# A change to a kernel

A Trainium2 kernel in Tile for eight cores. Each change is traced through the code before it is run; then its result is given, and at the end why.

## The inputs

From the reference program:

~~~python
D_MODEL = 1024
BATCH = 1
SEQ = 512
DEPTH = 2
GRID_W = 64
CTX_LEN = 256
D_MIX = D_MODEL
N_GROUPS_MIX = 4
GROUP_W = D_MIX // N_GROUPS_MIX
D_FF = 4 * D_MODEL
NORM_EPS = 1e-6
GN_EPS = 1e-5
CONV_K = 31
CONV_NORM_GROUPS = 4
RW_HEAD = 64
RW_HEADS = GROUP_W // RW_HEAD
RW_DECAY_LORA = 64
RW_A_LORA = 64
RW_GATE_LORA = 128
RW_LNX_EPS = 64e-5
POOL_WINDOWS = (2, 4, 8, 16)
POOL_CH = GROUP_W // len(POOL_WINDOWS)
MLA_HEADS = 4
MLA_NOPE = 64
MLA_ROPE = 32
MLA_V = 64
MLA_Q_RANK = 256
MLA_KV_RANK = 128
ROPE_BASE = 10000.0
Q_BLOCK = 128
N_CONV_IN = 2 * GROUP_W
N_POOL_IN = GROUP_W
N_Q_IN = MLA_Q_RANK
N_RW_IN = 3 * GROUP_W + RW_GATE_LORA + 2 * RW_DECAY_LORA + 2 * RW_A_LORA
N_KV_IN = MLA_KV_RANK + MLA_ROPE
OFF_POOL = N_CONV_IN
OFF_Q = OFF_POOL + N_POOL_IN
OFF_RW = OFF_Q + N_Q_IN
OFF_KV = OFF_RW + N_RW_IN
P_IN = OFF_KV + N_KV_IN
RW_R = 0
RW_K = GROUP_W
RW_V = 2 * GROUP_W
RW_G = 3 * GROUP_W
RW_W = RW_G + RW_GATE_LORA
RW_A = RW_W + 2 * RW_DECAY_LORA
~~~

The reference program's inputs, by name, type and shape, before any split over the cores:

~~~text
x: bfloat16 [1, 512, 1024]
c: bfloat16 [1, 1024]
ctx: bfloat16 [1, 256, 1024]
c_ctx: bfloat16 [1024]
ada_w: bfloat16 [2, 1024, 6144]
ada_b: bfloat16 [2, 6144]
norm1_g: bfloat16 [2, 1024]
norm2_g: bfloat16 [2, 1024]
w_in: bfloat16 [2, 1024, 2336]
w_out: bfloat16 [2, 1024, 1024]
conv_dw: bfloat16 [2, 31, 256]
conv_db: bfloat16 [2, 256]
conv_gn_g: bfloat16 [2, 256]
conv_gn_b: bfloat16 [2, 256]
conv_pw: bfloat16 [2, 256, 256]
pool_w: bfloat16 [2, 4, 64, 64]
pool_scale: bfloat16 [2, 256]
rw_mu_prev: bfloat16 [2, 1152]
rw_mu_next: bfloat16 [2, 1152]
rw_w0: bfloat16 [2, 2, 256]
rw_w2: bfloat16 [2, 2, 64, 256]
rw_a0: bfloat16 [2, 2, 256]
rw_a2: bfloat16 [2, 2, 64, 256]
rw_g2: bfloat16 [2, 128, 256]
rw_kk: bfloat16 [2, 256]
rw_ka: bfloat16 [2, 256]
rw_rk: bfloat16 [2, 4, 64]
rw_lnx_g: bfloat16 [2, 256]
rw_lnx_b: bfloat16 [2, 256]
mla_qn_g: bfloat16 [2, 256]
mla_wuq: bfloat16 [2, 256, 384]
mla_kvn_g: bfloat16 [2, 128]
mla_wukv: bfloat16 [2, 128, 512]
mlp_w1: bfloat16 [2, 1024, 4096]
mlp_w2: bfloat16 [2, 4096, 1024]
final_g: bfloat16 [1024]
~~~

## The kernel

This version passes the check below. Parts that the changes do not touch are left out, as marked.

~~~python
import contextlib
import numpy as np
import ml_dtypes
import concourse.bass as bass
from concourse import mybir
F = mybir.ActivationFunctionType
A = mybir.AluOpType
AX = mybir.AxisListType
BF = mybir.dt.bfloat16
F32 = mybir.dt.float32
G8 = [list(range(8))]
ALL8 = ("core_a", "core_b", "hbm")
HD = ("core_a", "core_b")
CDEC = 0.5 * float(np.exp(-0.5))
def input_shard_spec():
    return {
        "x": (None, ALL8, None),
        "ctx": (None, ALL8, None),
        "ada_w": (None, None, ALL8),
        "ada_b": (None, ALL8),
        "mlp_w1": (None, None, ALL8),
        "mlp_w2": (None, ALL8, None),
# ... lines 23 to 30 left out
def host_tables():
# ... lines 32 to 64 left out
    return cb.astype(ml_dtypes.bfloat16), cf
def bc(ap, axis, n):
    a = ap.unsqueeze(axis)
    shp = list(a.shape)
    shp[axis] = n
    return a.broadcast_to(shp)
def kernel(tc, ins, outs):
    nc = tc.nc
    V, S, P, T, DQ = nc.vector, nc.scalar, nc.gpsimd, nc.tensor, nc.sync
# ... lines 74 to 79 left out
    QS = [slice(0, 64), slice(64, 128)]
    MAN = {mybir.EngineType.PE, mybir.EngineType.DVE, mybir.EngineType.Activation, mybir.EngineType.Pool}
    MAN2 = {mybir.EngineType.PE, mybir.EngineType.DVE, mybir.EngineType.Activation}
    SYNC = mybir.DependencyInfo(mybir.DependencyClass.Sync, mybir.DependencyReason.DATA)
    hd64 = (pid // 2) * 64
    d64 = (pid % 2) * 64
    with tc.sbuf_pool(name="sb", bufs=1) as sb, tc.psum_pool(name="pA", bufs=4) as pA, \
            tc.psum_pool(name="pB", bufs=2) as pB, tc.psum_pool(name="pC", bufs=2) as pC:
        def st(name, shape, dt=BF, tag=None):
            return sb.tile(list(shape), dt, name=name, tag=tag or name)
        def pa(dt=F32):
            return pA.tile([128, 512 if dt == F32 else 1024], dt, tag="a", name="psa")
        def pb(dt=F32):
            return pB.tile([128, 512 if dt == F32 else 1024], dt, tag="b", name="psb")
        def pc(dt=F32):
            return pC.tile([128, 512 if dt == F32 else 1024], dt, tag="c", name="psc")
        def mm(out, lhsT, rhs, start=True, stop=True):
            return T.matmul(out, lhsT, rhs, start=start, stop=stop, skip_group_check=True)
        def tr(out, in_, ident):
            return T.transpose(out, in_, ident)
        def act(out, in_, f, **k):
            return S.activation(out, in_, f, **k)
        def tt(out, a, b, op, eng=None):
            return (eng or V).tensor_tensor(out=out, in0=a, in1=b, op=op)
        def ts(out, a, s1, s2, op0, op1=A.bypass, eng=None):
            return (eng or V).tensor_scalar(out, a, s1, s2, op0, op1)
        def stt(out, a, s, b, op0, op1):
            return V.scalar_tensor_tensor(out=out, in0=a, scalar=s, in1=b, op0=op0, op1=op1)
        def exchange(pairs):
            with tc.collective(replica_groups=G8, shared_outs=[o for o, _, _ in pairs], sems=1) as cc:
                (recv,) = cc.sems
                inc = 0
                for o, i, k in pairs:
                    inc += cc.remote_dma_broadcast_einops(o, i, remote_sem=recv, **k)
                cc.wait_inc(recv, inc, acquire=[o for o, _, _ in pairs])
# ... lines 115 to 120 left out
        RA = st("prowA", [32, 2, 128])
# ... lines 122 to 136 left out
        TRI = cb[:, 0:128]
# ... lines 138 to 166 left out
        def load_params():
            R = st("prow", [85, 2, 128])
# ... lines 169 to 197 left out
        def load_in(l, dep=None, part=0):
            if part != 2:
                W = {}
            wi = ins["w_in"][l].rearrange("(k p) c -> p k c", p=128)
            if part != 2:
                W["rwg"] = st("w_rwg", [128, 8, 1152])
            else:
                W = W0
            for k in ((0, 2, 4, 6), (0,), (2, 4, 6))[part]:
                later(dep, W["rwg"][:, k:k + 2, :], wi[:, k:k + 2, 1024:2176])
            if part == 1:
                return W
            W["qkv"] = st("w_qkv", [128, 8, 416])
            later(dep, W["qkv"][:, :, 0:256], wi[:, :, 768:1024])
            later(dep, W["qkv"][:, :, 256:416], wi[:, :, 2176:2336])
            return W
        def later(dep, out, in_):
            d = DQ.dma_start(out=out, in_=in_)
            if dep is not None:
                tc.add_manual_dep(d.ins, dep.ins.name, SYNC, reason="weights behind the exchange")
# ... lines 218 to 224 left out
        W0 = load_in(0, None, 1)
        parM = st("parM", [128, 24], F32)
        pars = st("par", [128, 2, 85], F32)
        SW = {}
# ... lines 229 to 235 left out
        SEG = ((0, 0, 64), (1, 64, 96))
        def load_poolw():
            for g in range(4):
                o = 64 * (g % 2)
                DQ.dma_start(out=SW["poolw"][o:o + 64, :, g // 2, o:o + 64], in_=ins["pool_w"][:, g].rearrange("l p c -> p l c"))
        def conv_diags(l, eng):
            cvd = st("cvd", [128, 62, 64])
            for j in range(0, 62, 16):
                n = min(16, 62 - j)
                tt(cvd[:, j:j + n, :], bc(I2, 1, n), bc(pars[:, l, j:j + n], 2, 64), A.mult, eng=eng)
            return cvd
        def load_cp(l, W):
            wi = ins["w_in"][l].rearrange("(k p) c -> p k c", p=128)
            W["cp"] = st("w_cp", [128, 8, 768], tag="big2")
            for k in range(0, 8, 4):
                DQ.dma_start(out=W["cp"][:, k:k + 4, :], in_=wi[:, k:k + 4, 0:768])
        def load_mix(l, W, dep):
            W["wukv"] = st("wukv", [128, 512])
            later(dep, W["wukv"][:], ins["mla_wukv"][l])
            W["wuq"] = st("wuq", [128, 2, 384])
            later(dep, W["wuq"][:], ins["mla_wuq"][l].rearrange("(k p) c -> p k c", p=128))
            W["g2"] = st("g2", [128, 256])
            later(dep, W["g2"][:], ins["rw_g2"][l])
            W["pw"] = st("pw", [128, 2, 256])
            later(dep, W["pw"][:], ins["conv_pw"][l].rearrange("(k p) c -> p k c", p=128))
        def load_out(l, W, dep):
            W["out"] = st("w_out", [128, 8, 1024])
            wo = ins["w_out"][l].rearrange("(k p) c -> p k c", p=128)
            for k in range(0, 8, 2):
                later(dep, W["out"][:, k:k + 2, :], wo[:, k:k + 2, :])
        def load_mlp(l, W, dep):
            W["w1"] = st("w1", [128, 8, 512])
            w1 = ins["mlp_w1"][l].rearrange("(k p) c -> p k c", p=128)
            W["w2"] = st("w2", [128, 4, 1024])
            w2 = ins["mlp_w2"][l].rearrange("(k p) c -> p k c", p=128)
            for k in range(2):
                later(dep, W["w1"][:, 4 * k:4 * k + 4, :], w1[:, 4 * k:4 * k + 4, :])
            for k in range(2):
                later(dep, W["w2"][:, 2 * k:2 * k + 2, :], w2[:, 2 * k:2 * k + 2, :])
        mines = {}
        def ada(l):
            if l == 0:
                aw = aw0
# ... lines 279 to 299 left out
        def gap():
            if gaps:
                gaps.pop(0)()
        def rms_rep(n, pool=pa, a=0):
            sq = st("sq", [128, 8, 96])
            act(sq[:, :, 0:n], x[:, :, a:a + n], F.Square)
# ... lines 306 to 319 left out
        def norm_mod(dst, pieces, gmi, m6, jb, n, done, lo=None, split=False):
            engs = {0: V, 1: P}
            xg = st("xg", [128, 8, 96], F32, tag="YB")
            def pre(segs):
                for s, a, b in segs:
                    tt(xg[:, :, a:b], x[:, :, a:b], bc(gmi[:, :, s], 2, b - a), A.mult, eng=engs[s])
            if not split:
                pre([sg for sg in SEG if sg[1] < n])
                R = rms_rep(n)
            for i, pc in enumerate(pieces):
                if split:
                    pre(pc)
                    a0 = pc[0][1]
                    R = rms_rep(pc[0][2] - a0, pa, a0)
# ... lines 334 to 344 left out
        def resid(po, m0, nm, a0, pc, m6, jg, rt, eng=None):
            for s, a, b in pc:
                t = rt[:, m0:m0 + nm, a:b]
                tt(t, po[:, :, a - a0:b - a0], bc(m6[:, jg, m0:m0 + nm, s], 2, b - a), A.mult)
            for s, a, b in pc:
                xs = x[:, m0:m0 + nm, a:b]
                last = tt(xs, xs, rt[:, m0:m0 + nm, a:b], A.add, eng=eng)
            return last
        def layer(l, W, m6, gm, hooks):
            NT = 96 if l == 0 else 64
            HT = NT // 2
# ... lines 356 to 358 left out
            NB = 3 if l == 0 else 2
            dgs = [st(f"dgs{g}", [128, 3, 64]) for g in range(3)]
            def mk_dgs(g):
                c0 = st(f"c0_{g}", [128, 1], F32)
                tt(c0[:], muc(g, 0), muc(g, 1), A.add)
                ts(c0[:], c0[:], -1.0, 1.0, A.mult, A.add)
                for s, col in ((0, muc(g, 0)), (1, c0[:]), (2, muc(g, 1))):
                    if g == 2:
                        ts(dgs[g][:, s, :], I2, col, hmask, A.mult, A.mult)
                    else:
                        ts(dgs[g][:, s, :], I2, col, None, A.mult)
            hooks["start"](mk_dgs)
            h = st("h", [128, 8, 96])
            hlo = st("hlo", [128, 8, 96], tag="Z1")
            hlast = norm_mod(lambda a, b: h[:, :, a:b], [[sg] for sg in SEG] if l else [SEG], gm[:, 0], m6, 0, 96, lambda i: None, hlo, split=bool(l))
            hooks["normed"](hlast, mk_dgs)
            wr = W["rwg"]
            wrk = wr[:, :, 0:512].rearrange("p k (a h c) -> p k h a c", a=2, h=4)
            wwa = wr[:, :, 896:1152].rearrange("p k (a d c) -> p k d a c", a=2, d=2)
            def fm(ps, j, w):
                for k in range(8):
                    wk = w(k)
                    if len(wk.shape) == 2:
                        mm(ps[:, 96 * j:96 * j + 96], wk, h[:, k, :], start=(k == 0), stop=(k == 7))
                    else:
                        for a in range(2):
                            mm(ps[64 * a:64 * a + 64, 96 * j:96 * j + 96], wk[:, a], h[:, k, :], start=(k == 0), stop=(k == 7))
# ... lines 386 to 388 left out
            with tc.manual_schedule(engines=MAN):
                p1, p2 = pa(), pa()
                for d in range(2):
                    fm(p1, d, lambda k: wwa[:, k, d])
                for hh in range(3):
                    fm(p1, 2 + hh, lambda k: wrk[:, k, hh])
                t3 = lambda p, a, b: p[:, 96 * a:96 * b].rearrange("p (a t) -> p a t", t=96)
                S.copy(sv[:, :, :, 0, :], bc(t3(p1, 0, 2), 1, 4))
                V.tensor_copy(sv[:, 0:3, :, 1, :], bc(t3(p1, 2, 5), 2, 2))
                fm(p2, 0, lambda k: wrk[:, k, 3])
                for a in range(2):
                    fm(p2, 1 + a, lambda k: wr[:, k, 512 + 128 * a:640 + 128 * a])
                S.copy(sv[:, 3, :, 1, :], bc(p2[:, 0:96], 1, 2))
                V.tensor_copy(src[:, 2, 0:4, :], bc(p2[:, 96:192], 1, 4))
                S.copy(src[:, 2, 4:8, :], bc(p2[:, 192:288], 1, 4))
                exchange([(pb3[:, m, a:b].rearrange("p (R t) -> p R t", R=8), src[:, m, :, c:d], dict(rearrange="R p S t -> S p R t"))
                          for m in range(3) for a, b, c, d in ((258, 770, 0, 64), (1, 257, 64, 96))])
                pq = pb()
# ... lines 407 to 410 left out
                for j in range(4):
                    fm(p3_, (2, 3, 0, 1)[j], lambda k: W["cp"][:, k, 128 * (2, 3, 0, 1)[j]:128 * (2, 3, 0, 1)[j] + 128])
            ms_ = tc.manual_schedule(engines=MAN)
            ms_.__enter__()
            ss2 = st("ss2", [96, 2], F32)
            scr = st("scr", [96, 256], tag="kkr")
            act(scr[:], pq[0:96, 0:256], F.Square, accum_out=ss2[:, 0:1])
            scr2 = st("scr2", [96, 128], tag="sqk")
            act(scr2[:], pq[0:96, 256:384], F.Square, accum_out=ss2[:, 1:2])
            ssv = st("ssv", [96, 2], F32)
            ts(ssv[:, 0:1], ss2[:, 0:1], 1.0 / 256, 1e-6, A.mult, A.add)
            ts(ssv[:, 1:2], ss2[:, 1:2], 1.0 / 128, 1e-6, A.mult, A.add)
            rs2 = st("rs2", [96, 2], F32)
            tt(rs2[:], ssv[:], mhalf[0:96, 0:2], A.pow, eng=P)
            def rope(dst, src, nh, n, tmpname, eng=V):
                t1 = st(tmpname + "a", [96, nh, 32], F32)
                t2 = st(tmpname + "b", [96, nh, 32], F32)
                tt(t1[0:n], src, bc(cosT[0:n], 1, nh), A.mult, eng=eng)
                for a in range(2):
                    for j in range(2):
                        o, q_ = 16 * a + 8 * j, 16 * a + 8 * (1 - j)
                        tt(t2[0:n, :, o:o + 8], src[:, :, q_:q_ + 8], bc(sinT[0:n, o:o + 8], 1, nh), A.mult, eng=eng)
                tt(dst, t1[0:n], t2[0:n], A.add, eng=eng)
            def stack(dst, src, lo_at, eng=V):
                hi = [j for j in range(3) if j != lo_at]
                for j in hi:
                    eng.tensor_copy(dst[:, :, j, :], src)
                tt(dst[:, :, lo_at, :], src, dst[:, :, hi[0], :], A.subtract, eng=eng)
            kv = {}
            def kv_thread():
# ... lines 441 to 445 left out
                qkn = st("qkn", [96, 384], F32)
                ts(qkn[:, 0:256], pq[0:96, 0:256], rs2[:, 0:1], None, A.mult)
                ts(qkn[:, 256:384], pq[0:96, 256:384], rs2[:, 1:2], None, A.mult)
                pt = pb()
                for i in range(3):
                    tr(pt[:, 96 * i:96 * i + 96], qkn[:, 128 * i:128 * i + 128], identf[0:96, 0:96])
                QN = st("QN", [128, 3, 2, 96])
                yield
                qg = st("qg", [128, 3, 96], F32, tag="s2")
                tt(qg[:], pt[:, 0:288].rearrange("p (i t) -> p i t", t=96), bc(par[:, 70:73], 2, 96), A.mult)
                S.copy(QN[:, :, 0, :], qg[:])
                tt(QN[:, :, 1, :], qg[:], QN[:, :, 0, :], A.subtract, eng=P)
                yield
                pt = pb(BF)
# ... lines 460 to 468 left out
                krT = st("krT", [96, 8, 96])
                exchange([(ckv[:], QN[:, 2], dict(repeat="R p a t -> S p R a t")),
                          (krT[:], krm[:], dict(repeat="R p t -> S p R t")),
                          (ckt[:], ctm[:], dict(repeat="R p t -> S p R t"))])
                kv["t"] = QN, ckv, ckt, krT
            def own_thread():
                tcg = st("tcg", [128, 192], F32)
                act(tcg[:], p3_[:, 192:384], F.Tanh, scale=0.5)
                stt(own[:, 0:2, :].rearrange("p a t -> p (a t)"), tcg[:], 1.0, p3_[:, 0:192], A.add, A.mult)
                yield
                p4_ = pc()
                for a in range(2):
                    fm(p4_, a, lambda k: W["cp"][:, k, 512 + 128 * a:640 + 128 * a])
                fm(p4_, 2, lambda k: wr[:, k, 768:896])
                S.copy(own[:, 2:5, :].rearrange("p a t -> p (a t)"), p4_[:, 0:288])
                exchange([(Eall[:, 1:9], own[:], dict(repeat="R p f t -> S p R f t"))])
            def groupnorm(src_ps, eps, nm):
                s6 = st(nm + "s6", [96, 4, 6], F32)
                mv = st(nm + "mv", [96, 4, 2], F32)
                for g in range(4):
                    V.bn_stats(s6[0:NT, g, :], src_ps[:, 64 * g:64 * g + 64])
                for g in range(4):
                    V.bn_aggr(mv[0:NT, g, :], s6[0:NT, g, :])
                ve = st(nm + "ve", [96, 4], F32)
                ts(ve[0:NT], mv[0:NT, :, 1], eps, None, A.add)
                rs = st(nm + "rs", [96, 4], F32)
                tt(rs[0:NT], ve[0:NT], mhalf[0:NT, 0:4], A.pow, eng=P)
                yield
                xh = st(nm + "xh", [96, 256])
                for g in range(4):
                    ts(xh[0:NT, 64 * g:64 * g + 64], src_ps[:, 64 * g:64 * g + 64], mv[0:NT, g, 0:1], rs[0:NT, g:g + 1], A.subtract, A.mult)
                return xh
            yd = {}
            u5 = st("u5", [128, 5, 3, 62])
            up = u5[:, 2:4]
            pgs = u5[:, 4]
            uc = u5[:, 0:2]
            def pool_thread():
                def nslot(s, a):
                    return Eall[:, bass.ds(pid + s, 1), :, a:a + 15].rearrange("p o f t -> p (o f) t")
                P.tensor_copy(u5[:, :, 0, 15:62], own[:, :, 0:47])
                P.tensor_copy(u5[:, :, 1, 0:47], own[:, :, 17:64])
                P.tensor_copy(u5[:, :, 0, 0:15], nslot(0, 49))
                P.tensor_copy(u5[:, :, 1, 47:62], nslot(2, 0))
                if NB == 3:
                    P.tensor_copy(u5[:, :, 2, 15:47], own[:, :, 64:96])
                    P.tensor_copy(u5[:, :, 2, 0:15], nslot(0, 81))
                    P.tensor_copy(u5[:, :, 2, 47:62], nslot(2, 64))
                yield
                s2 = st("s2", [128, 2, 3, 62], F32)
                s4 = st("s4", [128, 2, 3, 62], F32, tag="sq")
                s8 = st("s8", [128, 3, 62], F32, tag="s8")
                win = st("win", [128, 2, 3, 32], F32)
                for a in range(2):
                    tt(s2[:, a, 0:NB, 1:62], up[:, a, 0:NB, 0:61], up[:, a, 0:NB, 1:62], A.add, eng=P)
# ... lines 524 to 532 left out
                for a in range(2):
                    iv = invc[:, a, 0:NT].rearrange("p (b t) -> p b t", t=32)
                    tt(win[:, a, 0:NB], win[:, a, 0:NB], iv, A.mult, eng=P)
                    tt(dl[:, a, 0:NB], win[:, a, 0:NB], up[:, a, 0:NB, 15:47], A.subtract, eng=P)
                yield
                pp = pa()
                for a in range(2):
                    mm(pp[:, 96 * a:96 * a + NT], W["poolw"][:, a, :], dl[:, a, 0:NB].rearrange("p b t -> p (b t)"))
                for a in range(2):
                    act(ypl[:, a, 0:NT], pp[:, 96 * a:96 * a + NT], F.Copy, scale=par[:, 68 + a:69 + a])
                yd["ypl"] = ypl
                yield
                cg = st("cg", [128, 1], F32)
                tt(cg[:], muc(3, 0), muc(3, 1), A.add)
                ts(cg[:], cg[:], -1.0, 1.0, A.mult, A.add)
                zg = st("zg", [128, 3, 32], F32)
                ts(zg[:, 0:NB], pgs[:, 0:NB, 15:47], cg[:], None, A.mult)
                stt(zg[:, 0:NB], pgs[:, 0:NB, 14:46], muc(3, 0), zg[:, 0:NB], A.mult, A.add)
                stt(zg[:, 0:NB], pgs[:, 0:NB, 16:48], muc(3, 1), zg[:, 0:NB], A.mult, A.add)
                tg = st("tg", [128, 96], F32)
                act(tg[:, 0:NT], zg[:, 0:NB].rearrange("p b t -> p (b t)"), F.Tanh, scale=0.5)
                yield
                sgt = st("sgt", [128, 96])
                ts(sgt[:, 0:NT], tg[:, 0:NT], 0.5, 0.5, A.mult, A.add)
                yield
                pgt = pa()
# ... lines 559 to 563 left out
            def conv_thread():
# ... lines 565 to 569 left out
                            mm(pcv[q, 96 * a:96 * a + NT], hooks["cvd"][q, 2 * j + a, :], uc[q, a, 0:NB, j:j + 32], start=(j == 0), stop=(j == 30))
                        if j % 6 == 5:
                            yield
                for a in range(2):
                    act(cv[:, a, 0:NT], pcv[:, 96 * a:96 * a + NT], F.Identity, scale=0.5, bias=par[:, 62 + a:63 + a])
                yd["cv"] = True
                yield
                pt = pa(BF)
                for a in range(2):
                    tr(pt[0:NT, 128 * a:128 * a + 128], cv[:, a, 0:NT], ident[:])
                yield
                xh = yield from groupnorm(pt[0:NT, 0:256], 1e-5, "cg_")
                yield
                pt2 = pa(BF)
                for a in range(2):
                    tr(pt2[:, 96 * a:96 * a + NT], xh[0:NT, 128 * a:128 * a + 128], ident[0:NT, 0:NT])
                gh = st("gh", [128, 4], F32)
                ts(gh[:], par[:, 64:68], 0.5, None, A.mult)
                yield
                zc = st("zc", [128, 2, 96], F32)
                tcv = st("tcv", [128, 2, 96], F32)
                scv = st("scv", [128, 2, 96])
                for a in range(2):
                    o = pt2[:, 96 * a:96 * a + NT]
                    act(zc[:, a, 0:NT], o, F.Identity, scale=gh[:, a:a + 1], bias=gh[:, 2 + a:3 + a])
                    act(tcv[:, a, 0:NT], o, F.Tanh, scale=gh[:, a:a + 1], bias=gh[:, 2 + a:3 + a])
                    stt(scv[:, a, 0:NT], tcv[:, a, 0:NT], 1.0, zc[:, a, 0:NT], A.add, A.mult)
                yield
                ycv = st("ycv", [128, 2, 96])
                for m in range(2):
                    pcv = pa()
                    for a in range(2):
                        mm(pcv[:, 0:NT], W["pw"][:, a, 128 * m:128 * m + 128], scv[:, a, 0:NT], start=(a == 0), stop=(a == 1))
                    S.copy(ycv[:, m, 0:NT], pcv[:, 0:NT])
                yd["ycv"] = ycv
            def att_thread():
                QN, ckv, ckt, krT = kv["t"]
                sc = 96.0 ** -0.5
                wq4 = W["wuq"][:].rearrange("p k (h c) -> p k h c", h=4)
                wkv4 = W["wukv"][:].rearrange("p (h two v) -> p h two v", h=4, two=2)
                pt = pb(BF)
                for hh in range(4):
                    o = 64 * (hh % 2)
                    tr(pt[o:o + 64, 128 * (hh // 2):128 * (hh // 2) + 128], wkv4[:, hh, 0, :], ident[:])
                wukT = st("wukT", [128, 2, 128])
                S.copy(wukT[:].rearrange("p a c -> p (a c)"), pt[:, 0:256])
                def hilo(dst, ps, direct=False):
                    if direct:
                        S.copy(dst[0], ps)
                        tt(dst[1], ps, dst[0], A.subtract)
                        return
                    f = st("hlf", [128, 2, 96], F32, tag="tcg")
                    S.copy(f[:, :, 0:NT], ps)
                    S.copy(dst[0], f[:, :, 0:NT])
                    tt(dst[1], f[:, :, 0:NT], dst[0], A.subtract, eng=P)
                yield
                pqn = pb()
# ... lines 627 to 654 left out
                qrf = st("qrf", [96, 4, 32], F32)
                qrs = st("qrs", [96, 4, 32], F32, tag="sq")
                S.copy(qrs[0:NT], pqr[0:NT, 0:128].rearrange("p (h c) -> p h c", h=4))
                rope(qrf[0:NT], qrs[0:NT], 4, NT, "qr", P)
# ... lines 659 to 666 left out
                PT = st("PT", [96, 8, 384], tag="hid")
                def score(dst, n_, hh, t0, t1, r0, r1, k0, k1):
                    a, b = ((qab[:, 0, hh, t0:t1], ckv[:, r0:r1, 0, k0:k1]), (qab[:, 1, hh, t0:t1], ckv[:, r0:r1, 0, k0:k1]),
                            (qab[:, 0, hh, t0:t1], ckv[:, r0:r1, 1, k0:k1]), (qrT[:, hh, t0:t1], krT[:, r0:r1, k0:k1]))[n_]
                    return mm(dst, a, b, start=(n_ == 0), stop=(n_ == 3))
                def softmax(parts, name, pr):
# ... lines 673 to 677 left out
                    if len(parts) == 2:
                        tt(mx[:, 0:1], mx[:, 0:1], mx[:, 1:2], A.max)
                    ts(mx[:, 2:3], mx[:, 0:1], -sc, None, A.mult)
                    for i, (ps, d) in enumerate(parts):
                        act(d, ps.rearrange("p (r t) -> p r t", r=d.shape[1]), F.Exp, scale=sc, bias=mx[:, 2:3], accum_out=sm[:, i:i + 1])
                        yield
                    if len(parts) == 2:
                        tt(sm[:, 0:1], sm[:, 0:1], sm[:, 1:2], A.add)
                    V.reciprocal(sm[:, 2:3], sm[:, 0:1])
                    return sm[:, 2:3]
                def flip(pr, o, pool):
                    pt = pool(BF)
                    for r in range(8):
                        tr(pt[0:96, 128 * r:128 * r + 128], pr[:, r, :], ident[:])
                    V.tensor_copy(PT[:, :, o:o + 128], pt[0:96, :].rearrange("p (r t) -> p r t", r=8))
# ... lines 693 to 695 left out
                yd["yat"] = yat
                def out_rows(pool, c, n, inv, put):
                    pol = pool()
                    for r in range(8):
                        mm(pol[:, 0:128], ckt[:, r, :], PT[:, r, 128 * c:128 * c + 128], start=(r == 0), stop=(r == 7))
                    S.copy(ol[:, 128 * c:128 * c + 128], pol[:, 0:128])
                    yield
                    po = pool()
                    for i in range(128 // n):
                        mm(po[n * i:n * i + n, 0:64], ol[:, 128 * c + n * i:128 * c + n * i + n], wkv4[:, i if n == 32 else 2 * c + i, 1, :])
                    act(yt[:, c, :], po[:, 0:64], F.Copy, scale=inv)
                    yield
                    put(pool(BF))
                def pair(hp, sp, pool):
                    s1, s2 = sp(), sp()
# ... lines 711 to 716 left out
                    pr = sb.tile([128, 8, 96], BF, name="pr", tag="pr", bufs=2)
                    inv = yield from softmax([(s1[:, 0:384], pr[:, 0:4, :]), (s2[:, 0:384], pr[:, 4:8, :])], f"l{hp}", pr)
                    flip(pr, 128 * hp, pool)
                    yield
                    def put(pt):
                        for e in range(2):
                            q = slice(64 * e, 64 * e + 64)
                            tr(pt[q, 0:64], yt[q, hp, :], ident[q, q])
                        S.copy(yat[:, hp, 0:64], pt[:, 0:64])
                    yield from out_rows(pool, hp, 64, inv, put)
                def context(pool):
                    s1 = pool()
# ... lines 729 to 732 left out
                    prc = sb.tile([128, 8, 96], BF, name="pr", tag="pr", bufs=2)
# ... lines 734 to 737 left out
                    def put(pt):
                        tr(pt[0:64, 0:128], yt[:, 2, :], ident[:])
                        for e in range(2):
                            S.copy(yat[64 * e:64 * e + 64, :, 64:96], pt[0:64, 0:128].rearrange("p (h e t) -> p h e t", e=2, t=32)[:, :, e, :])
# ... lines 742 to 746 left out
            def runs(r, g, o, n):
                if o + 128 * n <= 771:
                    return pb3[r, g, o:o + 128 * n].rearrange("q (i u) -> q i u", u=128)[:, :, 0:64]
                return pb3[r, g, o - 64:o - 64 + 128 * n].rearrange("q (i u) -> q i u", u=128)[:, :, 64:128]
            def shift2(g):
                z = [pa(), pa()]
                for i0, n, o in ((0, 2, 0), (2, 4, 257)):
                    for t in range(3):
                        for p in range(2):
                            for r in range(2):
                                mm(z[r][QS[p], 64 * i0:64 * i0 + 64 * n], dgs[g][QS[r], t, :], runs(QS[r], g, o + 64 * p + t, n), start=(t == 0), stop=(t == 2))
                return z
            lo = slice(64, 128)
            DM, DC = 0, 0
# ... lines 761 to 763 left out
            BV = st("BV", [128, 12, 64])
# ... lines 765 to 817 left out
            EC = st("EC", [64, 6, 2], F32)
            ECf = st("ECf", [64, 12], F32)
            ECb = st("ECb", [64, 12], F32)
            YB = st("YB", [64, 2, 12, 64])
            threads = dict(kv=kv_thread(), own=own_thread(), pool=pool_thread(), conv=conv_thread(), att=att_thread(), val=value_thread())
            if hooks["mixed"]:
                threads["ada"] = hooks["mixed"]()
            def fill(nm, n=1):
                if nm not in threads:
                    return
                for _ in range(n):
                    if next(threads[nm], 0) == 0:
                        return
# ... lines 831 to 868 left out
            for hh in range(2):
# ... lines 870 to 873 left out
                plv = pl[:, 0:384].rearrange("p (i c) -> p i c", c=128)
                act(Ein[:, 3 * hh:3 * hh + 3, :], plv[:, :, 0:64], F.Exp, scale=-1.0)
                act(Eis[:, 3 * hh:3 * hh + 3, :], plv, F.Exp)
            D2 = st("D2", [128, 6], F32)
            ts(D2[:], ssk[:, 0:6], 1e-24, None, A.max)
            V.reciprocal(D2[:], D2[:])
            dD = st("dD", [128, 6, 64])
            tt(dD[:], bc(I2, 1, 6), bc(D2[:], 2, 64), A.mult)
            fill("kv", 2)
            pD = pa()
            for q in QS:
                mm(pD[q, 0:384], ones64[q, :], dD[q].rearrange("p i t -> p (i t)"))
            av = st("av", [128, 384], tag="sgw")
            ts(av[:], tha[:], 0.5, 0.5, A.mult, A.add)
            uv = st("uv", [128, 384], tag="th")
            ts(uv[:], av[:], hdc(1), hka[:, 0:1], A.mult, A.add)
            kd = st("kd", [128, 384])
            tt(kd[:], zks[:], uv[:], A.mult)
            t1 = st("t1", [128, 384], tag="zal")
            tt(t1[:], kkr[:], av[:], A.mult)
            fill("att", 1)
            kkn = st("kkn", [128, 384])
            tt(kkn[:], kkr[:], pD[:, 0:384], A.mult)
            AR = st("AR", [128, 6, 2, 64])
            BK = st("BK", [128, 6, 2, 64])
# ... lines 899 to 901 left out
            tt(rkd[:], zrs[:], kd[:], A.mult, eng=P)
            fill("own")
            def warm(ps, n):
                for _ in range(n):
                    mm(ps[:, 0:512], ident[:], wsrc[:, 0:512])
            def mmp(d, lhsT, rhs, i0=0, n=6):
                ps = pa()
                w = rhs(0, QS[0]).shape[-1]
                warm(ps, d)
                for i in range(i0, i0 + n):
                    for q in QS:
                        first = mm(ps[q, w * (i - i0):w * (i - i0) + w], lhsT(i, q), rhs(i, q))
                if d < 0:
                    hooks["gathered"](first)
                return ps[:, 0:w * n].rearrange("p (i t) -> p i t", t=w)
            sel = lambda t: (lambda i, q: t[q, i, :])
            flat2 = lambda t: (lambda i, q: t[q, i].rearrange("p a t -> p (a t)"))
            Q = st("Q0", [128, 6, 64])
            U = st("U0", [128, 6, 64])
            Uo = st("Uo", [128, 6, 64])
            AA = st("AA", [128, 6, 128])
            Z = st("Z0", [128, 6, 128])
            M1 = st("M1", [128, 6, 64])
            pus, pvs = [], []
            for hh in range(2):
# ... lines 927 to 930 left out
                tt(Rt[:, sl], v3(zrs)[:, sl], Eis[:, sl, 0:64], A.mult)
                pvs.append(mmp(hh - 1, lambda i, q: AR[q, i, 0, :], flat2(BK), 3 * hh, 3))
                pus.append(mmp(0, lambda i, q: BK[q, i, 0, :], flat2(AR), 3 * hh, 3))
            zraw = st("zraw", [128, 6, 128], tag="Z1")
            for hh in range(2):
                sl = slice(3 * hh, 3 * hh + 3)
                tt(Q[:, sl, :], pvs[hh][:, :, 0:64], bc(mQA[:, 0:64], 1, 3), A.mult)
                tt(U[:, sl, :], pus[hh][:, :, 0:64], bc(mUR[:, 0:64], 1, 3), A.mult)
                S.copy(AA[:, sl, 64:128], pvs[hh][:, :, 64:128])
                S.copy(zraw[:, sl, :], pus[hh])
            tt(M1[:], Q[:], bc(I2, 1, 6), A.add)
            tt(Uo[:], zraw[:, :, 0:64], bc(mUo, 1, 6), A.mult, eng=P)
            tt(Z[:, :, 0:64], zraw[:, :, 64:128], bc(mINC, 1, 6), A.mult, eng=P)
            tt(AA[:, :, 64:128], AA[:, :, 64:128], bc(mQA[:, 64:128], 1, 6), A.mult, eng=P)
            fill("pool")
            def ev(name, ps, eng, add=None):
                t = st(name, [128, 6, 64], tag=dict(N1="U0", NT1="Q0", N2="U2", NT2="Q2", NT4="U4", M2="tha", M3="kkr").get(name, name))
                if add is not None:
                    tt(t[:], ps, add[:], A.add)
                elif eng is S:
                    S.copy(t[:], ps)
                else:
                    V.tensor_copy(t[:], ps)
                return t
            def zstep(lhsT, Zi, name, neg=False):
                Zn = st(name, [128, 6, 128], tag=dict(Z2="Z0").get(name, name))
                for hh in range(2):
                    sl = slice(3 * hh, 3 * hh + 3)
                    pz = mmp(DM if hh == 0 else 0, sel(lhsT), sel(Zi), 3 * hh, 3)
                    if neg:
                        stt(Zn[:, sl, :], Zi[:, sl, :], -1.0, pz, A.mult, A.subtract)
                    else:
                        tt(Zn[:, sl, :], pz, Zi[:, sl, :], A.add)
                return Zn
            pu, pv = mmp(DM, sel(Q), sel(U)), mmp(0, sel(U), sel(Q))
            U2, Q2 = ev("U2", pu, S), ev("Q2", pv, V)
            fill("val")
            fill("att")
            pT = pc(BF)
            for i in range(6):
# ... lines 971 to 974 left out
            U4, M2 = ev("U4", pu, S), ev("M2", pv, V, M1)
            S.copy(Z[:, :, 64:128], pT[:, 0:384].rearrange("p (i t) -> p i t", t=64))
            S.copy(AA[:, :, 0:64], pT[:, 384:768].rearrange("p (i t) -> p i t", t=64))
            fill("val")
            M3 = ev("M3", mmp(DM, sel(U4), sel(M2)), V, M2)
            fill("val")
            fill("att")
            pn, pnt = mmp(DM, sel(M3), sel(Uo)), mmp(0, sel(Uo), sel(M3))
            N, NT_ = ev("N1", pn, S), ev("NT1", pnt, V)
            Z1 = st("Z1", [128, 6, 128])
            for hh in range(2):
                pz = mmp(0, sel(M3), sel(Z), 3 * hh, 3)
                (S.copy if hh else V.tensor_copy)(Z1[:, 3 * hh:3 * hh + 3, :], pz)
            fill("val")
            fill("att")
            pn, pnt = mmp(DM, sel(NT_), sel(N)), mmp(0, sel(N), sel(NT_))
            N2, NT2 = ev("N2", pn, S), ev("NT2", pnt, S)
            Z2 = zstep(NT_, Z1, "Z2")
            fill("val")
            fill("att")
            NT4 = ev("NT4", mmp(DM, sel(N2), sel(NT2)), S)
            fill("val")
            Z3 = zstep(NT2, Z2, "Z1")
            fill("val")
            Z = zstep(NT4, Z3, "Z2", neg=True)
            fill("val", 2)
            fill("conv")
            Wt = st("Wt", [128, 12, 128])
            Wv = Wt[:].rearrange("q (g i p) t -> q g i p t", p=2, g=2)
            pwg = []
            for g in range(2):
                pws = [pb(), pb()] if g else [pa(), pa()]
                for ii in range(3):
                    for p in range(2):
                        mm(pws[p][:, 128 * ii:128 * ii + 128], ident[:], base[:, 6 * g + 2 * ii + p, :], start=(ii == 0), stop=False)
                pwg.append(pws)
            for g in range(2):
                pws = pwg[g]
                for ii in range(3):
                    for p in range(2):
                        mm(pws[p][:, 128 * ii:128 * ii + 128], AA[QS[p], 3 * g + ii, :], Z[QS[p], 3 * g + ii, :], start=False, stop=True)
                V.tensor_copy(Wv[:, g, :, 0, :], pws[0][:, 0:384].rearrange("q (i t) -> q i t", t=128))
                S.copy(Wv[:, g, :, 1, :], pws[1][:, 0:384].rearrange("q (i t) -> q i t", t=128))
            P.memset(SVf[0:64, 0, :], 0.0)
            P.memset(SVb[0:64, 3, :], 0.0)
            of = list(range(12))
            ob = [3, 2, 1, 0] + list(range(11, 3, -1))
            pys = [pa(), pa()]
            begun = set()
            FILL = [("val", "conv"), ("val", "att"), ("h0", "ada"), ("h0",), ("h0",), ("h0", "pool"), ("h0", "conv"), ("h0", "conv", "pool"), ("h0", "conv"), ("h0", "conv", "pool"), ("h0", "conv", "conv")]
            def y_part(c, lhsT, rhs):
                b = c // 6
                mm(pys[b][0:64, 64 * (c % 6):64 * (c % 6) + 64], lhsT, rhs, start=(b not in begun), stop=True)
                begun.add(b)
            for n in range(12):
                cf_, cb_ = of[n], ob[n]
                if n < 11:
                    pf, pbk = pa(), pa()
                    warm(pf, DC)
                    mm(pf[0:64, 0:64], Wt[:, cf_, 64:128], SVf[:, cf_, :])
                    ts(SVf[0:64, of[n + 1], :], pf[0:64, 0:64], ECf[:, cf_:cf_ + 1], None, A.mult)
                    mm(pbk[0:64, 0:64], Wt[:, cb_, 64:128], SVb[:, cb_, :])
                    act(SVb[0:64, ob[n + 1], :], pbk[0:64, 0:64], F.Copy, scale=ECb[:, cb_:cb_ + 1])
                y_part(cf_, SVf[:, cf_, :], Wt[:, cf_, 0:64])
                y_part(cb_, SVb[0:64, cb_, :], Wt[0:64, cb_, 0:64])
                if n < 11:
                    for nm in FILL[n]:
                        fill(nm)
            S.copy(YB[:, 0, 0:6, :].rearrange("p c t -> p (c t)"), pys[0][0:64, 0:384])
            V.tensor_copy(YB[:, 0, 6:12, :].rearrange("p c t -> p (c t)"), pys[1][0:64, 0:384])
            def rwkv_out_thread():
                yrp = pa()
                for hh in range(4):
                    for d in range(2):
                        first = mm(yrp[0:NT, 64 * hh:64 * hh + 64], YR[:, 2 * hh + d, 0, 0:NT], I2[0:64, :], start=(d == 0), stop=(d == 1))
                hooks["turned"](first)
                xhr = yield from groupnorm(yrp[0:NT, 0:256], 64e-5, "rg_")
                yield
                pbs = pa()
                for hh in range(4):
                    for d in range(2):
                        mm(pbs[64 * (hh % 2):64 * (hh % 2) + 64, 96 * (hh // 2):96 * (hh // 2) + NT], I2[0:64, :], YR[:, 2 * hh + d, 1, 0:NT], start=(d == 0), stop=(d == 1))
                yield
                pt = pa(BF)
                for a in range(2):
                    tr(pt[:, 96 * a:96 * a + NT], xhr[0:NT, 128 * a:128 * a + 128], ident[0:NT, 0:NT])
                yield
                yrw = st("yrw", [128, 2, 96])
                yrt = st("yrt", [128, 2, 96], F32)
                for a in range(2):
                    act(yrt[:, a, 0:NT], pt[:, 96 * a:96 * a + NT], F.Identity, scale=par[:, 73 + a:74 + a], bias=par[:, 75 + a:76 + a])
                    tt(yrt[:, a, 0:NT], yrt[:, a, 0:NT], pbs[:, 96 * a:96 * a + NT], A.add)
                tt(yrw[:, :, 0:NT], yrt[:, :, 0:NT], yd["gate"][:, :, 0:NT], A.mult)
                yd["yrw"] = yrw
            YR = st("YR", [64, 8, 2, 96])
            prs = [(YR[:, :, a, 0:64], YB[:, a, 4:12, :], dict(rearrange="R v S t -> S v R t")) for a in range(2)]
            if l == 0:
                prs += [(YR[:, :, a, 64:96], YB[:, a, 0:4, :].rearrange("v c (u t) -> v (c u) t", t=32),
                         dict(rearrange="R v S t -> S v R t")) for a in range(2)]
            exchange(prs)
            mper = 4
            pos = []
            def out_part(po, m0, parts, first):
                for m in range(m0, m0 + mper):
                    for k, src in parts:
                        mm(po[:, NT * (m - m0):NT * (m - m0) + NT], W["out"][:, k, 128 * m:128 * m + 128], src[:, k % 2, 0:NT],
                           start=(first and m == m0 and k == 0), stop=(k == 3))
            def out_thread():
                for nm in ("pool", "conv"):
                    fill(nm, 40)
                for i in range(8 // mper):
                    pos.append(pb())
                for i in range(8 // mper):
                    out_part(pos[i], mper * i, [(k, yd[("ycv", "", "ypl")[k // 2]]) for k in (0, 1, 4, 5)], True)
                    yield
                for nm in ("h0", "h1", "hc"):
                    if nm in threads:
                        fill(nm, 40)
                for i in range(8 // mper):
                    out_part(pos[i], mper * i, [(k, yd["yat"]) for k in (6, 7)], False)
                yield
            threads["out"] = out_thread()
            ORDER = """h1 h1 conv* hc h1 pool h1 pool conv h1 hc conv h1 h1 hc pool rwo conv h0 h1 rwo h0 hc conv h1 rwo conv hc h0 rwo h1 conv rwo hc
                h1 h0 hc out h1 out rwo hc out"""
            threads["rwo"] = rwkv_out_thread()
            for nm in ORDER.split():
                if nm == "conv*":
                    while not yd.get("cv"):
                        fill("conv")
                elif nm in threads:
                    fill(nm)
            fill("rwo", 9)
            fill("out", 9)
            yrw = yd["yrw"]
            rt = st("rtmp", [128, 8, 96], F32, tag="hid")
            for i, po in enumerate(pos):
                out_part(po, mper * i, ((2, yrw), (3, yrw)), False)
                hooks["res"] = resid(po[:, 0:mper * NT].rearrange("p (m t) -> p m t", t=NT), mper * i, mper, 0, [sg for sg in SEG if sg[1] < NT], m6, 2, rt, V if i else P)
            ms_.__exit__(None, None, None)
            PCS = [[(1, 64, 96)], [(0, 0, 64)]] if l == 0 else [[(0, 0, 32)], [(0, 32, 64)]]
            OFF = [pc[0][1] for pc in PCS]
            HTS = [pc[0][2] - pc[0][1] for pc in PCS]
            h2 = [st(f"h2_{c}", [128, 8, HTS[c]], tag=("kkn", "zks")[c] if HTS[c] < 64 else "Wt") for c in range(2)]
            bases = [0, HTS[0], HTS[0] + HTS[1]]
            blk = [hflat[:, 64 * bases[c]:64 * bases[c + 1]].rearrange("p (r k t) -> p r k t", r=8, k=8) for c in range(2)]
            def h2at(a, b):
                c = OFF.index(a)
                return h2[c][:, :, 0:b - a]
            with tc.collective(replica_groups=G8, shared_outs=blk, sems=2) as cc:
                def send(c):
                    cc.remote_dma_broadcast_einops(blk[c], h2[c][:], remote_sem=cc.sems[c], repeat="R p k t -> S p R k t")
# ... lines 1126 to 1130 left out
            for c in range(2):
                NC = 8 * HTS[c]
                for m in range(4):
# ... lines 1134 to 1138 left out
                    rl = sb.tile([128, 512], BF, name="rl", tag="pr", bufs=2)
                    act(rl[:, 0:NC], ph[:, 0:NC], F.Relu)
                    tt(hid[:, m, 8 * bases[c]:8 * bases[c + 1]], rl[:, 0:NC], rl[:, 0:NC], A.mult)
            mo = st("mo", [128, 6144], tag="big2")
            mov = [mo[:, 64 * bases[c]:64 * bases[c + 1]].rearrange("p (r m t) -> p r m t", r=8, m=8) for c in range(2)]
            with tc.collective(replica_groups=G8, shared_outs=blk, sems=2) as cc:
                for c in (1, 0):
                    NC = 8 * HTS[c]
# ... lines 1147 to 1160 left out
            for c in (1, 0):
                NC = 8 * HTS[c]
# ... lines 1163 to 1166 left out
        def finish_ada(g):
            while True:
                try:
                    next(g)
                except StopIteration as e:
                    return e.value
        ada0 = ada(0)
        next(ada0)
        parA = st("parA", [128, 2, 32], F32)
# ... lines 1176 to 1195 left out
        for nm in ("w2d", "a2d", "w0", "poolw"):
            W0[nm] = SW[nm][:, 0]
        load_cp(0, W0)
        load_mix(0, W0, None)
        aw1, nx, cvds = {}, {}, {}
        def start0(mk):
            def one():
                V.memset(SW["poolw"][:], 0.0)
                V.tensor_copy(base[0:64, :, 64:128], bc(I2[0:64], 1, 12))
                next(lp)
            def two():
                next(lp)
                mk(0)
            gaps.extend((one, two))
        def normed0(inst, mk):
            mk(1)
            mk(2)
            next(lp)
            ms0.__exit__(None, None, None)
            load_poolw()
            with tc.issue_after(inst.ins):
                hk0["cvd"] = conv_diags(0, V)
        def normed1(inst, mk):
            for g in range(3):
                mk(g)
        def gathered0(inst):
            load_out(0, W0, inst)
            aw1["t"] = st("ada_w", [128, 8, 768], tag="big2")
            src = ins["ada_w"][1].rearrange("(k p) c -> p k c", p=128)
            for m in range(3):
                later(inst, aw1["t"][:, :, 256 * m:256 * m + 256], src[:, :, 256 * m:256 * m + 256])
            load_mlp(0, W0, inst)
        def turned0(inst):
            nx["W"] = load_in(1, inst)
            for nm in ("w2d", "a2d", "w0", "poolw"):
                nx["W"][nm] = SW[nm][:, 1]
        def mixed0():
            nx["ada"] = ada(1)
            next(nx["ada"])
            next(nx["ada"])
            yield
        def gathered2_0(inst):
            load_mix(1, nx["W"], inst)
            load_out(1, nx["W"], inst)
        def normed2_0(inst):
            with tc.issue_after(inst.ins):
                hk1["cvd"] = conv_diags(1, V)
        hk0 = dict(turned=turned0, prev=xfirst, wsrc=pb3[:].rearrange("p a t -> p (a t)"), normed2=normed2_0, normed=normed0, start=start0, gathered=gathered0, mixed=mixed0, gathered2=gathered2_0)
        hk1 = dict(turned=lambda i: None, normed2=lambda i: None, normed=normed1, start=lambda mk: None, gathered=lambda i: load_mlp(1, nx["W"], i), mixed=None, gathered2=lambda i: None)
        layer(0, W0, m60, gm0, hk0)
        load_cp(1, nx["W"])
        hk1["wsrc"] = hk0["wsrc"]
        hk1["prev"] = hk0["end"]
        with tc.issue_after(hk0["res"].ins):
            mod1 = finish_ada(nx["ada"])
        layer(1, nx["W"], *mod1, hk1)
        R = rms_rep(64)
        xo = st("xo", [128, 8, 64], tag="h")
        xr = st("xr", [128, 8, 96], F32, tag="YB")
        tt(xr[:, :, 0:64], x[:, :, 0:64], bc(R[:, 0:64], 1, 8), A.mult)
        for k in range(8):
            ts(xo[:, k, :], xr[:, k, 0:64], pars[:, 0, 77 + k:78 + k], None, A.mult)
        pt = pa(BF)
        for k in range(8):
# ... lines 1260 to 1262 left out
        oall = st("oall", [64, 8, 1024], tag="w_out")
        exchange([(oall[:], om[:], dict(repeat="R p f -> S p R f"))])
        DQ.dma_start(out=outs[0][0].rearrange("(r p) f -> p r f", p=64), in_=oall[:])
~~~

## The check

Each version is built for the chip and then run in the instruction-level simulator with its race detector on. The run must end, and the outputs must be finite and agree with the reference within bounds. A version can fail by a data race, a semaphore race, a deadlock, NaN or inf, wrong values, a read of memory that it has not written, or a refusal by the build. The simulator fills memory that was never written with NaN and refuses most reads of bytes that still belong to an earlier tile. Tile gives a tile its slot at its first write; tiles of one tag take their slots in the order in which the code first writes them, while other ready work may be reordered; a deadlock over slots is found when the kernel is built.

## Change 1, to the kernel above

~~~diff
--- before.py
+++ after.py
@@ -493,10 +493,12 @@
                 ts(ve[0:NT], mv[0:NT, :, 1], eps, None, A.add)
                 rs = st(nm + "rs", [96, 4], F32)
                 tt(rs[0:NT], ve[0:NT], mhalf[0:NT, 0:4], A.pow, eng=P)
+                xc = st(nm + "xc", [96, 256], F32, tag="sq")
+                g4 = lambda t: t.rearrange("p (g c) -> p g c", g=4)
+                tt(g4(xc[0:NT]), g4(src_ps), bc(mv[0:NT, :, 0], 2, 64), A.subtract)
                 yield
                 xh = st(nm + "xh", [96, 256])
-                for g in range(4):
-                    ts(xh[0:NT, 64 * g:64 * g + 64], src_ps[:, 64 * g:64 * g + 64], mv[0:NT, g, 0:1], rs[0:NT, g:g + 1], A.subtract, A.mult)
+                tt(g4(xh[0:NT]), g4(xc[0:NT]), bc(rs[0:NT], 2, 64), A.mult)
                 return xh
             yd = {}
             u5 = st("u5", [128, 5, 3, 62])
@@ -591,7 +593,7 @@
                 scv = st("scv", [128, 2, 96])
                 for a in range(2):
                     o = pt2[:, 96 * a:96 * a + NT]
-                    act(zc[:, a, 0:NT], o, F.Identity, scale=gh[:, a:a + 1], bias=gh[:, 2 + a:3 + a])
+                    ts(zc[:, a, 0:NT], o, gh[:, a:a + 1], gh[:, 2 + a:3 + a], A.mult, A.add)
                     act(tcv[:, a, 0:NT], o, F.Tanh, scale=gh[:, a:a + 1], bias=gh[:, 2 + a:3 + a])
                     stt(scv[:, a, 0:NT], tcv[:, a, 0:NT], 1.0, zc[:, a, 0:NT], A.add, A.mult)
                 yield
@@ -996,6 +998,7 @@
             fill("val")
             Z3 = zstep(NT2, Z2, "Z1")
             fill("val")
+            fill("ada")
             Z = zstep(NT4, Z3, "Z2", neg=True)
             fill("val", 2)
             fill("conv")
@@ -1021,7 +1024,7 @@
             ob = [3, 2, 1, 0] + list(range(11, 3, -1))
             pys = [pa(), pa()]
             begun = set()
-            FILL = [("val", "conv"), ("val", "att"), ("h0", "ada"), ("h0",), ("h0",), ("h0", "pool"), ("h0", "conv"), ("h0", "conv", "pool"), ("h0", "conv"), ("h0", "conv", "pool"), ("h0", "conv", "conv")]
+            FILL = [("val", "conv"), ("val", "att"), ("h0",), ("h0",), ("h0",), ("h0", "pool"), ("h0", "conv"), ("h0", "conv", "pool"), ("h0", "conv"), ("h0", "conv", "pool"), ()]
             def y_part(c, lhsT, rhs):
                 b = c // 6
                 mm(pys[b][0:64, 64 * (c % 6):64 * (c % 6) + 64], lhsT, rhs, start=(b not in begun), stop=True)
@@ -1054,16 +1057,17 @@
                 for hh in range(4):
                     for d in range(2):
                         mm(pbs[64 * (hh % 2):64 * (hh % 2) + 64, 96 * (hh // 2):96 * (hh // 2) + NT], I2[0:64, :], YR[:, 2 * hh + d, 1, 0:NT], start=(d == 0), stop=(d == 1))
+                yrt = st("yrt", [128, 2, 96], F32)
+                for a in range(2):
+                    act(yrt[:, a, 0:NT], pbs[:, 96 * a:96 * a + NT], F.Identity, bias=par[:, 75 + a:76 + a])
                 yield
                 pt = pa(BF)
                 for a in range(2):
                     tr(pt[:, 96 * a:96 * a + NT], xhr[0:NT, 128 * a:128 * a + 128], ident[0:NT, 0:NT])
                 yield
                 yrw = st("yrw", [128, 2, 96])
-                yrt = st("yrt", [128, 2, 96], F32)
-                for a in range(2):
-                    act(yrt[:, a, 0:NT], pt[:, 96 * a:96 * a + NT], F.Identity, scale=par[:, 73 + a:74 + a], bias=par[:, 75 + a:76 + a])
-                    tt(yrt[:, a, 0:NT], yrt[:, a, 0:NT], pbs[:, 96 * a:96 * a + NT], A.add)
+                for a in range(2):
+                    stt(yrt[:, a, 0:NT], pt[:, 96 * a:96 * a + NT], par[:, 73 + a:74 + a], yrt[:, a, 0:NT], A.mult, A.add)
                 tt(yrw[:, :, 0:NT], yrt[:, :, 0:NT], yd["gate"][:, :, 0:NT], A.mult)
                 yd["yrw"] = yrw
             YR = st("YR", [64, 8, 2, 96])
@@ -1094,7 +1098,7 @@
                     out_part(pos[i], mper * i, [(k, yd["yat"]) for k in (6, 7)], False)
                 yield
             threads["out"] = out_thread()
-            ORDER = """h1 h1 conv* hc h1 pool h1 pool conv h1 hc conv h1 h1 hc pool rwo conv h0 h1 rwo h0 hc conv h1 rwo conv hc h0 rwo h1 conv rwo hc
+            ORDER = """h0 h1 h1 conv* hc h1 pool h1 pool conv h1 hc conv h1 h1 hc pool rwo conv h0 h1 rwo h0 hc conv h1 rwo conv hc h0 rwo h1 conv rwo hc
                 h1 h0 hc out h1 out rwo hc out"""
             threads["rwo"] = rwkv_out_thread()
             for nm in ORDER.split():
@@ -1219,11 +1223,11 @@
             for g in range(3):
                 mk(g)
         def gathered0(inst):
-            load_out(0, W0, inst)
             aw1["t"] = st("ada_w", [128, 8, 768], tag="big2")
             src = ins["ada_w"][1].rearrange("(k p) c -> p k c", p=128)
             for m in range(3):
                 later(inst, aw1["t"][:, :, 256 * m:256 * m + 256], src[:, :, 256 * m:256 * m + 256])
+            load_out(0, W0, inst)
             load_mlp(0, W0, inst)
         def turned0(inst):
             nx["W"] = load_in(1, inst)
~~~

### Trace

1. The hunks in order.
   - Hunk 1, `groupnorm`: new SBUF tile `xc` [96,256] F32 on tag `sq`. It is written from `src_ps` before the yield and read after it by one `tensor_tensor` into `xh`.
   - Hunk 2, `conv_thread`: `zc` moves from ScalarE to VectorE `ts`, reading PSUM `pt2` and `gh`.
   - Hunk 3: `fill("ada")` added before the last `zstep`.
   - Hunk 4, `FILL`: "ada" is removed from entry 2, and entry 10 becomes `()`, dropping one `h0` and two conv fills.
   - Hunk 5, `rwkv_out_thread`: `yrt` is written from `pbs` right after the matmuls, then updated by `stt` with `pt`.
   - Hunk 6, `ORDER`: a leading `h0`.
   - Hunk 7, `gathered0`: `load_out` now follows the `ada_w` loads.

2. Hunk 1, shapes. `src_ps` is [NT,256], with NT 96 in layer 0 and 64 in layer 1. `g4` gives [NT,4,64]. `mv[0:NT, :, 0]` is [NT,4], broadcast on axis 2 to [NT,4,64], and `rs[0:NT]` likewise. The subtraction has one PSUM tensor input (`pt` or `yrp`) and one SBUF input, which respects the limit of one PSUM tensor input that the Trainium skill's PSUM page states. The second op has both inputs in SBUF, starting at partition 0. The arithmetic (x-mean)*rs is unchanged up to where rounding occurs. Shapes and operands are legal.

3. Hunk 1, bytes. `xc` takes 256*4 = 1024 bytes per partition. Tag `sq` already holds `sq` [128,8,96] bf16 = 1536 bytes and `s4` 2*3*62*4 = 1488 bytes. The slot does not grow.

4. Hunk 1, slot lifetime. The pool has `bufs=1` and `st` passes `tag=tag or name`, so tag `sq` has one slot. Its visible users inside the mixer are `s4` (pool thread), `qrs` (att thread), and now two tiles: `cg_xc` from the conv thread and `rg_xc` from the rwo thread. Each new tile lives across the yield in `groupnorm`. Question: can `rg_xc` be first written while `cg_xc` still has a reader to come?

5. Position of the conv thread at the start of `ORDER`. The tap loop yields at j = 5, 11, 17, 23, 29, so there are at least five yields before `yd["cv"] = True`. Lines 565 to 569 are left out, so an outer loop may double that. Conv fills before `ORDER` are now: one before `Wt`, then entries 0, 6, 7, 8 and 9 of `FILL`, six in all. With exactly five yields the sixth fill sets `cv` and stops at the yield after it. With more yields, `conv*` runs `while not yd.get("cv")` and stops at that same yield. Either way, once `conv*` is done the thread stands exactly after `yd["cv"] = True`.

6. The conv fills after `conv*`, by hand:
   - Resumption 1: `pt = pa(BF)`, two transposes, yield.
   - Resumption 2: `bn_stats`, `bn_aggr`, `ve`, `rs`, then the write of `cg_xc`, yield inside `groupnorm`.
   - Resumption 3: `xh` is written from `cg_xc`, its only read.

7. `ORDER` as written: `h0 h1 h1 conv* hc h1 pool h1 pool conv h1 hc conv h1 h1 hc pool rwo conv`. The first `conv` is resumption 1 and the second is resumption 2, so `cg_xc` is written there. Then come h1, h1, hc, pool and `rwo`. The third `conv`, resumption 3, follows that `rwo`.

8. The first `rwo` fill. `threads["rwo"]` is fresh. It emits the `yrp` matmuls and `hooks["turned"](first)`, then enters `groupnorm(yrp[0:NT, 0:256], 64e-5, "rg_")`, and there is no yield before that call. It therefore runs through `tt(g4(xc[0:NT]), ...)` and writes `rg_xc` before its first yield. Name and tile differ, but the tag is the same single slot `sq`. The code order on VectorE is: write `cg_xc`, write `rg_xc`, then read `cg_xc` into `xh`.

9. Could that order be rearranged so the read goes first? `ms_ = tc.manual_schedule(engines=MAN)` was entered before these threads and is closed by `ms_.__exit__` only after the residual. `MAN` contains `EngineType.DVE`, so VectorE keeps the written order here. The write of `rg_xc` needs the slot, the slot is released after the last access of `cg_xc`, and that access is the `xh` op queued behind the write on the same engine. The `xh` op cannot start until the write is done. This is a closed cycle, and it arises in layer 0 and identically in layer 1, since neither the thread set nor `ORDER` changes the relative position of these fills. In the version before, `mv`, `rs` and `xh` had tags with `nm` in them, so no slot was shared across the two groupnorms.

10. Could another thread push conv further before that `rwo`? `out_thread` does `fill(nm, 40)` for conv, but the first `out` in `ORDER` comes much later. The printed parts of the pool, kv and own threads do not fill conv. The left-out lines of att, pair and context cannot be read, and nothing printed suggests they fill it. The cycle stands on the printed lines.

11. Other users of `sq`. The visible declaration of `s4` sits in a pool segment begun before or around the `FILL` rounds; lines 524 to 532 are left out, so its last read is not visible. `qrs` is written and given to `rope` without a visible yield between. Neither removes the finding.

12. Hunk 2: `ts` with one PSUM input and [128,1] scalars `gh` in SBUF computes the same scale-and-bias. `zc` is F32 and is read by the following `stt`. No fault.

13. Hunks 3 and 4: `mixed0` calls `next(nx["ada"])` twice and needs `aw1["t"]`, set in `gathered0`. That hook runs in `mmp` when d < 0, at `mmp(hh - 1, ...)` for hh = 0, before `Z`. The earlier fill comes after it. In layer 1 `hooks["mixed"]` is None, so `fill` returns. The body of `ada` is left out.

14. Hunk 5: `yrt` = pbs + bias, then pt*scale + yrt. This is the same sum. `pbs` is now read earlier, and the in-place `stt` has PSUM `pt` and SBUF `yrt`, so one PSUM tensor. Its [128,1] scalar starts in quadrant 0, like `yrt`. Numbers hold.

15. Hunks 6 and 7: the leading `h0` advances a generator that later has `fill(nm, 40)` anyway. Moving `load_out` changes the DMA issue order on one queue only; each load gets its dependency on `inst` through `later`. Whether tag `big2` is free by then depends on `w_cp`, last read in `own_thread` by PE; `fill("own")` precedes `gathered0`, so its readers are already written.

16. Weighing. The values, operands and space hold. The single-slot tag `sq` is claimed by `rg_xc` between the write and the only read of `cg_xc`, with VectorE in manual order, and this is certain on every schedule. The forecast is a slot deadlock found when the kernel is built.

Verdict before the run: it deadlocks (chance of passing: 5 in 100).

### Result

The version deadlocked.

~~~text
concourse.bass_interp.DeadlockException: Deadlock detected!
Tile rg_xc_1826 (needed by I-1827, InstTensorTensor from kernel.py::103) is waiting for a slot of tag 'sq' of pool 'sb' (bufs=1); all of that tag's slots are held by cg_xc_1782.
If the tiles on a line above must be live at the same time, raise bufs= for their tag or give some of them another tag.
Core 0, ins I-1829, InstTensorTensor from kernel.py::103 deadlocked waiting for instruction I-1827, InstTensorTensor from kernel.py::103 to start in instruction I-1829
Core 0, ins I-1842, InstTensorTensor from kernel.py::103 deadlocked waiting for instruction I-1827, InstTensorTensor from kernel.py::103 to complete in instruction I-1842
Core 0, ins I-1847, InstReciprocal from kernel.py::688 deadlocked waiting for instruction I-1842, InstTensorTensor from kernel.py::103 to start in instruction I-1847
Core 0, ins I-1857, InstTensorCopy from kernel.py::694 deadlocked waiting for instruction I-1847, InstReciprocal from kernel.py::688 to start in instruction I-1857
Core 0, ins I-1859, InstMatmult from kernel.py::99 deadlocked waiting for instruction I-1829, InstTensorTensor from kernel.py::103 to complete in instruction I-1859
Core 0, ins I-1860, InstMatmult from kernel.py::99 deadlocked waiting for instruction I-1829, InstTensorTensor from kernel.py::103 to complete in instruction I-1860
Core 0, ins I-1860, InstMatmult from kernel.py::99 deadlocked waiting for instruction I-1859, InstMatmult from kernel.py::99 to start in instruction I-1860
Core 0, ins I-1862, InstTensorScalarPtr from kernel.py::105 deadlocked waiting for instruction I-1857, InstTensorCopy from kernel.py::694 to start in instruction I-1862
Core 0, ins I-1863, InstTensorTensor from kernel.py::103 d
~~~

## Trying a fix

Step 8 of the trace, with steps 7 and 9, found it: rg_xc_1826, written by I-1827, waits for tag 'sq', held by cg_xc_1782, whose reader queues behind it. The repair gives each groupnorm a tag of its own thread, "zc" or "yrt", whose namesake is first written after the xc read.

~~~diff
--- before.py
+++ after.py
@@ -494,5 +494,5 @@
                 rs = st(nm + "rs", [96, 4], F32)
                 tt(rs[0:NT], ve[0:NT], mhalf[0:NT, 0:4], A.pow, eng=P)
-                xc = st(nm + "xc", [96, 256], F32, tag="sq")
+                xc = st(nm + "xc", [96, 256], F32, tag="zc" if nm == "cg_" else "yrt")
                 g4 = lambda t: t.rearrange("p (g c) -> p g c", g=4)
                 tt(g4(xc[0:NT]), g4(src_ps), bc(mv[0:NT, :, 0], 2, 64), A.subtract)
~~~

Within each thread the write of xc, its read into xh and the later write of zc or yrt stand in that order, so neither slot depends on the other thread. Each slot grows from 768 to 1024 bytes, 512 bytes per partition in all. A full SBUF, a left-out user of either tag, or a PSUM wait from the reordered fills that the first deadlock hid could still fail it; these are smaller risks. Chance of passing: 80 in 100.

The patched version passed the check.

The run confirms that separate tags remove the wait and that 512 more bytes per partition fit; the patched version was not run on a chip. It does not test each hunk alone. The patch cures the fault and keeps the whole change, giving up only those bytes. Moving the `xc` subtraction behind the `yield` in `groupnorm`, beside its reader, would be another place to mend, but it was not tried.

## Why change 1 failed

The deciding rule is one slot per tag at `bufs=1`, held until the last access of its tile. It comes from the code and the message. Before the change `groupnorm` read `src_ps` directly after its `yield`, and the tiles that it carried across, `mv` and `rs`, had a tag for each thread. No SBUF slot of `groupnorm` was therefore shared by the two. What step 9 says of slots holds for SBUF only: `src_ps`, also carried across the `yield`, is a PSUM tile of tag `a`, which both threads use, but that tag has four slots.

On a chip. The build stops while the instructions are being ordered, so no program exists and nothing reaches a chip.

The trace in hindsight. Steps 6 to 9 hold and decided it. The recount agrees: six printed conv fills before `ORDER`, at least five tap-loop yields, 1024 bytes for `xc` against 1536 and 1488.

Steps 5, 10, 11 and 13 flag left-out lines themselves. Step 15 rests on them without saying so: `own_thread` yields before its `p4_` reads of `W["cp"]`, and only one `fill("own")` is printed. Step 5 counts only the printed conv fills and does not say that left-out lines of `layer`, such as 831 to 868, could hold more, which could carry the thread past the point it names. The message settles the outcome that steps 5 and 10 argue for. The patched version passed with the other hunks unchanged, which closes the doubts of steps 13 and 15 for the checker. The doubt of step 11 went with the tag, since `xc` no longer shares `sq`. That layer 1 has the same cycle, as step 9 says, follows from the code; the failing version stopped before any run could show it.

To carry over. When a new tile in a generator shared by two threads lives across a `yield` on a single-slot tag, list the fills in written order and check that the first instance's last read comes before the second's first write. Where it does not, the read must be able to run while that write waits for the slot. Here it could not: both are on VectorE, and manual order will not move the read forward.
